# A change to a kernel

A Trainium2 kernel in Tile. Each change is traced through the code before it is run; then its result is given, and at the end why.

## The inputs

From the reference program:

~~~python
D_MODEL = 1024
BATCH = 1
SEQ = 512
DEPTH = 2
CHUNK = 64
Q_BLOCK = 128
HEAD_DIM = 64
D_MIX = D_MODEL
A_HEADS = 6
A_LEFT_CHUNKS = 8
A_REL_MAX = 128
A_NUM_REL = CHUNK + A_REL_MAX
B_HEADS = 5
IDX_HEADS = 8
IDX_DIM = 32
TOPK_MAX = 256
C_HEADS = 5
C_Q_RANK = 384
C_KV_RANK = 256
C_NOPE = 64
C_ROPE = 32
C_V = 64
D_FF = 2816
ROPE_THETA = 10000.0
EPS = 1e-6
NEG = -1e30
A_W = A_HEADS * HEAD_DIM
B_W = B_HEADS * HEAD_DIM
C_W = C_HEADS * C_V
IN_SIZES = (A_W, A_W, A_W, B_W, B_W, B_W, IDX_HEADS * IDX_DIM, IDX_DIM, IDX_HEADS,
            C_Q_RANK, C_KV_RANK, C_ROPE)
D_IN = 3 * A_W + 3 * B_W + IDX_HEADS * IDX_DIM + IDX_DIM + IDX_HEADS + C_Q_RANK + C_KV_RANK + C_ROPE
DEPTH_2 = 1
N_MEM = 256
FOX_HEADS = D_MODEL // HEAD_DIM
FOX_W = FOX_HEADS * HEAD_DIM
SB_HEADS = D_MODEL // HEAD_DIM
SB_W = SB_HEADS * HEAD_DIM
LRU_W = D_MODEL
LRU_BLOCKS = D_MODEL // HEAD_DIM
LRU_BW = LRU_W // LRU_BLOCKS
LRU_CONV = 4
LRU_C = 8.0
MEM_HEADS = 4
MEM_W = MEM_HEADS * MEM_HD
def setup_inputs(seed=0):
    out = dict(first_inputs(seed))
    for name, value in second_inputs(seed + 1).items():
        if name != "x":
            out[name + "_2"] = value
    return out
def setup_inputs(seed=0):
    import zlib
    import numpy as np
    out = dict(_drawn_inputs(seed))
    spreads = {}
    factors = {'ffn1_norm': 3.017,
     'mix_norm': 2.918,
     'a_rel_bias': 4.658,
     'c_q_norm': 8.0,
     'c_kv_norm': 8.0,
     'ffn2_norm': 3.848,
     'attn_norm_g_2': 6.161,
     'mem_norm_g_2': 8.0,
     'fox_q_norm_g_2': 8.0,
     'fox_k_norm_g_2': 8.0,
     'lru_conv_b_2': 4.781,
     'lru_b_a_2': 46.94,
     'lru_b_x_2': 40.879,
     'mem_q_norm_g_2': 8.0,
     'mem_k_norm_g_2': 8.0,
     'b_gate_2': 29.943,
     'ffn_norm_g_2': 14.202,
     'ffn_conv_b_2': 40.447}
    for name, (base, spread) in spreads.items():
        noise = np.random.default_rng([zlib.crc32(name.encode()), seed]).standard_normal(out[name].shape)
        drawn = base * np.exp(spread * noise) if base else spread * noise
        out[name] = __import__('jax').numpy.asarray(drawn.astype(out[name].dtype))
    for name, factor in factors.items():
        out[name] = (out[name] * factor).astype(out[name].dtype)
    return out
~~~

## The kernel

This version passes the check below. Parts that the changes do not touch are left out, as marked.

~~~python
import numpy as np
from contextlib import ExitStack
import concourse.bass as bass
import concourse.tile as tile
from concourse import mybir
import concourse._compat as _compat
def _warn_once_fixed(msg, *args, **kwargs):
    pass
_compat.warn_once_per_call_stack = _warn_once_fixed
_compat.log.warn_once_per_call_stack = _warn_once_fixed
FT = mybir.dt.float32
FR = mybir.dt.float32r
AF = mybir.ActivationFunctionType
OP = mybir.AluOpType
P = 128
S = 512
D = 1024
KD = 8
DFF = 2816
NF = 22
HALVES = ((0, 12), (12, 22))
DEPTH = 2
NEG = -1e30
EPS = 1e-6
A_H, B_H, C_H = 6, 5, 5
OFF = (0, 128, 384, 768)
YAT = ((0, 0), (0, 1), (1, 0), (3, 0), (3, 1), (1, 1), (2, 0), (2, 1))
BANKS = {"pd": 2, "pm": 1, "pa": 2, "pt": 2, "po": 1}
TBUFS = {"tiny": 3, "ta": 5, "t8": 1}
FBUFS = {"f": 4, "g": 2, "fa": 2}
SLOTS = {"hs": 8, "ys": 8, "qk": 4, "v": 4, "e": 2, "pt": 4}
PRM = {}
NPRM = 0
def _prm(name, n):
    global NPRM
    PRM[name] = NPRM
    NPRM += n
for _l in range(DEPTH):
    _prm(f"ffn1_{_l}", 8)
    _prm(f"mix_{_l}", 8)
    _prm(f"ffn2_{_l}", 8)
    _prm(f"cq_{_l}", 3)
    _prm(f"ckv_{_l}", 2)
_prm("final", 8)
for _n, _c in (("attn2", 8), ("memn", 8), ("ffnn2", 8), ("fqg", 1), ("fkg", 1), ("cw", 32), ("cb", 8), ("ba", 8),
               ("bx", 8), ("lam", 8), ("mqg", 2), ("mkg", 2), ("bg", 32), ("fcw", 66), ("fcb", 22), ("bf", 1)):
    _prm(_n, _c)
def _cols(W, cols):
    K = W.shape[0]
    return W[:, cols].reshape(K // P, P, len(cols)).transpose(1, 0, 2).reshape(P, -1)
def _tiles(W, n=P):
    K, N = W.shape
    return np.ascontiguousarray(
        W.reshape(K // P, P, N // n, n).transpose(2, 1, 0, 3).reshape(N // n, P, K // P * n))
def _down(W):
    out = []
    for a, b in HALVES:
        g = (b - a) // 2
        h = W[a * P:b * P].reshape(2, g, P, 8, P).transpose(3, 0, 2, 1, 4).reshape(16, P, g * P)
        out.append(np.ascontiguousarray(h))
    return out
def _rot_table(dim, rows):
    inv = (np.float32(10000.0) ** (-np.arange(0, dim, 2, dtype=np.float32) / np.float32(dim))).astype(np.float32)
    ang = (np.arange(S, dtype=np.float32)[None, :] * inv[:, None]).astype(np.float32)
    c, s = np.cos(ang).astype(np.float32), np.sin(ang).astype(np.float32)
    c = np.concatenate([c, c], 0)
    s = np.concatenate([-s, s], 0)
    r = rows // dim
    return np.tile(c, (r, 1)), np.tile(s, (r, 1))
def layout(i):
    i = {k: np.asarray(v) for k, v in i.items()}
    o = {}
    o["xT"] = np.ascontiguousarray(i["x"][0].T.reshape(KD, P, S))
    pc = []
    for l in range(DEPTH):
        for n in ("ffn1_norm", "mix_norm", "ffn2_norm", "c_q_norm", "c_kv_norm"):
            pc.append(i[n][l].reshape(-1, P).T)
    pc.append(i["final_norm"].reshape(-1, P).T)
    j = {k[:-2]: v[0] if k != "mem_2" else v for k, v in i.items() if k.endswith("_2")}
    for n in ("attn_norm_g", "mem_norm_g", "ffn_norm_g"):
        pc.append(j[n].reshape(-1, P).T)
    for n in ("fox_q_norm_g", "fox_k_norm_g"):
        pc.append(np.tile(j[n], 2)[:, None])
    pc.append(j["lru_conv_w"].reshape(32, P).T)
    for n in ("lru_conv_b", "lru_b_a", "lru_b_x", "lru_lambda", "mem_q_norm_g", "mem_k_norm_g"):
        pc.append(j[n].reshape(-1, P).T)
    pc.append(j["b_gate"].reshape(32, P).T)
    pc.append(j["ffn_conv_w"].reshape(66, P).T)
    pc.append(j["ffn_conv_b"].reshape(22, P).T)
    pc.append(np.concatenate([j["b_forget"], np.zeros(P - 16, np.float32)])[:, None])
    o["prm"] = np.ascontiguousarray(np.concatenate(pc, 1))
    o["memT"] = np.ascontiguousarray(j["mem"][0].T.reshape(KD, P, 256))
    w = j["w_in"]
    at = {"fq": 0, "fk": 1024, "fv": 2048, "ff": 3072, "lx": 3088, "lg": 4112, "sq": 5136, "sk": 6160, "sv": 7184,
          "mq": 8208}
    for n in ("fq", "fk", "lx", "lg", "sq", "sk", "mq"):
        o[f"w2{n}"] = _tiles(w[:, at[n]:at[n] + D])
    for n in ("fv", "sv"):
        v = w[:, at[n]:at[n] + D].reshape(2, 4, P, 4, 256).transpose(3, 0, 2, 1, 4).reshape(8, P, 1024)
        o[f"w2{n}"] = np.ascontiguousarray(v)
    o["w2ff"] = np.ascontiguousarray(_cols(w, np.arange(3072, 3088)))
    o["w2gt"] = _tiles(w[:, 9232:])
    for n in ("a", "x"):
        b = j[f"lru_w_{n}"].reshape(8, 2, 64, 64)
        z = np.zeros((8, P, P), np.float32)
        z[:, :64, :64] = b[:, 0]
        z[:, 64:, 64:] = b[:, 1]
        o[f"w2l{n}_"] = np.ascontiguousarray(z.transpose(1, 0, 2).reshape(P, 1024))
    o["w2mk"] = _tiles(j["w_mem_kv"][:, :D])
    o["w2mv"] = np.ascontiguousarray(
        j["w_mem_kv"][:, D:].reshape(4, 2, P, 2, 512).transpose(3, 0, 2, 1, 4).reshape(8, P, 1024))
    o["w2br"] = np.concatenate([_tiles(j["w_branch"][n]) for n in range(4)])
    o["w2o"] = _tiles(j["w_out"])
    o["w2ug"] = _tiles(j["w_up"][:, :DFF])
    o["w2uv"] = _tiles(j["w_up"][:, DFF:])
    o["w2da"], o["w2db"] = _down(j["w_down"])
    for l in range(DEPTH):
        for f in (1, 2):
            o[f"wg{f}_{l}"] = _tiles(i[f"ffn{f}_w_gate"][l])
            o[f"wu{f}_{l}"] = _tiles(i[f"ffn{f}_w_up"][l])
            o[f"wd{f}a_{l}"], o[f"wd{f}b_{l}"] = _down(i[f"ffn{f}_w_down"][l])
        w = i["w_in"][l]
        r32 = np.arange(32)
        sw = np.concatenate([r32[16:], r32[:16]])
        ar = np.arange
        tl = [ar(2112, 2240), ar(2240, 2368), np.concatenate([2368 + r32, 2368 + sw, 3048 + r32, np.tile(ar(2400, 2408), 4)])]
        tl += [ar(a, a + P) for a in (2408, 2536, 2664, 2792, 2920)]
        tl += [ar(a, a + P) for a in (0, 384, 128, 512, 256, 640)]
        tl += [ar(a, a + P) for a in (1152, 1472, 1280, 1600)] + [np.concatenate([ar(1408, 1472), ar(1728, 1792)])]
        o[f"win_{l}"] = np.ascontiguousarray(np.stack([_cols(w, t) for t in tl]))
        av = w[:, 768:1152].reshape(4, 2, P, 384).transpose(0, 2, 1, 3).reshape(4, P, 768)
        o[f"wav_{l}"] = np.ascontiguousarray(av)
        bv = w[:, 1792:2112].reshape(4, 2, P, 320).transpose(0, 2, 1, 3).reshape(4, P, 640)
        o[f"wbv_{l}"] = np.ascontiguousarray(bv)
        uq = i["c_w_uq"][l]
        hq = []
        for h in range(C_H):
            b = 96 * h
            hq.append(np.concatenate([ar(b, b + 64), b + 64 + r32, b + 64 + sw]))
        o[f"wuq_{l}"] = np.ascontiguousarray(np.stack([_cols(uq, t) for t in hq]))
        ukv = i["c_w_ukv"][l].reshape(256, C_H, 2, 64).transpose(0, 2, 1, 3).reshape(256, 2, 320)
        o[f"wukv_{l}"] = np.ascontiguousarray(ukv.reshape(2, P, 2, 320).transpose(2, 1, 0, 3).reshape(2, P, 640))
        o[f"wo_{l}"] = _tiles(i["w_out"][l])
        rel = np.clip(ar(P)[:, None] + 384 - ar(S)[None, :], -63, 128) + 63
        o[f"rel_{l}"] = np.ascontiguousarray(i["a_rel_bias"][l][:, rel])
    cb, sb = _rot_table(64, P)
    ci, si = _rot_table(32, P)
    c1, s1 = _rot_table(32, 32)
    o["tabs"] = np.stack([cb, sb, ci, si, np.concatenate([c1, s1, c1, s1], 0)])
    e = np.eye(32, dtype=np.float32)
    fold = np.zeros((P, P), np.float32)
    fold[0:32] = np.tile(e, (1, 4))
    fold[32:64] = np.tile(e, (1, 4))
    o["cst"] = np.ascontiguousarray(np.concatenate([np.eye(P, dtype=np.float32), fold], 1))
    return o
class Build:
    def __init__(self, ctx, tc, I):
        self.tc, self.nc, self.I = tc, tc.nc, I
        nc = self.nc
        e = ctx.enter_context
        self.hlp = e(tc.tile_pool(name="hlp", bufs=1))
        self.wp = e(tc.tile_pool(name="wp", bufs=3))
        self.xp = e(tc.tile_pool(name="xp", bufs=1))
        self.fp = e(tc.tile_pool(name="fp", bufs=7))
        self.sp = e(tc.tile_pool(name="sp", bufs=2))
        self.cp = e(tc.tile_pool(name="cp", bufs=1))
        self.np_ = e(tc.tile_pool(name="np_", bufs=1))
        self.tp = e(tc.tile_pool(name="tp", bufs=6))
        self.pp = e(tc.tile_pool(name="pp", bufs=1, space=bass.MemoryType.PSUM))
        self.dp = e(tc.tile_pool(name="dp", bufs=1, space=bass.MemoryType.DRAM))
        self.prm = self.cp.tile([P, NPRM], FT, name="prm")
        nc.sync.dma_start(self.prm, I["prm"])
        self.cst = self.cp.tile([P, 2 * P], FT, name="cst")
        nc.sync.dma_start(self.cst, I["cst"])
        self.ident = self.cst[:, :P]
        sm = self.cp.tile([P, 16], FT, name="sm")
# ... lines 177 to 182 left out
    def consts(self):
        nc = self.nc
        BF = mybir.dt.bfloat16
# ... lines 186 to 189 left out
        self.idb = c.tile([P, P], BF, name="idb")
# ... lines 191 to 194 left out
        self.chm = c.tile([P, P], BF, name="chm")
# ... lines 196 to 199 left out
        self.sbm = c.tile([P, P], BF, name="sbm")
# ... lines 201 to 204 left out
        self.fxm = c.tile([P, P], BF, name="fxm")
# ... lines 206 to 217 left out
    def hl(self, tag):
        return self.hlp.tile([P, 2, S], FR, name=tag, bufs=SLOTS[tag])
    def f(self, tag="f"):
        return self.fp.tile([P, S], FT, name=tag, bufs=FBUFS[tag])
    def mx(self):
        return self.xp.tile([P, S], FT, name="x", bufs=8)
    def ps(self, tag="pd"):
        return self.pp.tile([P, S], FT, name=tag, bufs=BANKS[tag])
    def tiny(self, n=1, tag="tiny"):
        t = self.tp.tile([P, 8], FT, name=tag, bufs=TBUFS[tag])
        return t[:, :n]
    def g(self, name, k=0):
        c = PRM[name] + k
        return self.prm[:, c:c + 1]
    def load_x(self, first):
        for k in range(KD):
            t = self.mx()
            self.nc.sync.dma_start(t, self.I["xT"][k])
            self.x.append(t)
            if first and k in (0, 2):
                self.early.append(self.weights(first.pop(0), D))
    def weights(self, ap, n):
        nc = self.nc
        raw = self.wp.tile([P, 1024], FT, name="raw", bufs=2)
        h = self.wp.tile([P, 1024], FR, name="wh", bufs=4)
        lo = self.wp.tile([P, 1024], FR, name="wl", bufs=4)
        nc.sync.dma_start(raw[:, :n], ap)
        nc.scalar.activation(h[:, :n], raw[:, :n], AF.Copy)
        self.wc += 1
        e = nc.vector if self.wc % 2 else nc.gpsimd
        e.tensor_sub(lo[:, :n], raw[:, :n], h[:, :n].bitcast(FT))
        return h, lo
    def split(self, dst, src, rows=slice(0, P), cols=slice(0, S), eng=None):
        nc = self.nc
        nc.scalar.activation(dst[rows, 0, cols], src, AF.Copy)
        (eng or nc.vector).tensor_sub(dst[rows, 1, cols], src, dst[rows, 0, cols].bitcast(FT))
    def mm3(self, out, wh, wl, xh, xl, start, stop):
        mm = self.nc.tensor.matmul
        mm(out, wh, xh, start=start, stop=False)
        mm(out, wh, xl, start=False, stop=False)
        mm(out, wl, xh, start=False, stop=stop)
    def proj(self, out, w, hs, off=0, m=P, stride=None, start=True, stop=True):
        wh, wl = w
        stride = stride or m
        n = len(hs)
        for k, h in enumerate(hs):
            c = slice(k * stride + off, k * stride + off + m)
            self.mm3(out, wh[:, c], wl[:, c], h[:, 0, :], h[:, 1, :], start and k == 0, stop and k == n - 1)
    def rstd(self, xs, d):
        acc = None
        for x in xs:
            acc = self.square(acc, x)
        pb, y = self.rstd_of(acc, d)
        rb = self.np_.tile([P, S], FT, name="rb", bufs=1)
        self.nc.scalar.activation(rb, pb, AF.Copy)
        return rb, y
    def square(self, acc, x):
        nc = self.nc
        q = self.f("g")[:, :x.shape[-1]]
        nc.scalar.activation(q, x, AF.Square)
        if acc is None:
            return q
        nc.gpsimd.tensor_add(acc, acc, q)
        return acc
    def rstd_of(self, acc, d):
        nc = self.nc
        pt = self.ps("pm")
        for t in range(4):
            nc.tensor.matmul(pt[:, t:t + 1], acc[:, t * P:(t + 1) * P], self.ones[:, 0:1], start=True, stop=True)
        m, y = self.tiny(4), self.np_.tile([P, 8], FT, name="rc", bufs=2)[:, :4]
        nc.vector.tensor_scalar(m, pt[:, 0:4], 1.0 / d, EPS, op0=OP.mult, op1=OP.add)
        self.rsqrt(y, m, 4)
        for t in range(4):
            nc.tensor.transpose(pt[:, t * P:(t + 1) * P], y[:, t:t + 1].to_broadcast([P, P]), self.ident)
        return pt, y
    def rsqrt(self, y, m, n):
        nc = self.nc
        e = self.tiny(n)
        nc.vector.memset(e, -0.5)
        nc.gpsimd.tensor_tensor(y, m, e, op=OP.pow)
        t = self.tiny(n)
        for _ in range(1):
            nc.vector.tensor_mul(t, y, y)
            nc.vector.tensor_mul(t, t, m)
            nc.vector.tensor_scalar(t, t, -0.5, 1.5, op0=OP.mult, op1=OP.add)
            nc.vector.tensor_mul(y, y, t)
    def scaled(self, x, g, tag="hs"):
        nc = self.nc
        t = self.hl(tag)
        nc.scalar.activation(t[:, 0, :], x, AF.Copy, scale=g)
        nc.vector.scalar_tensor_tensor(t[:, 1, :], x, g, t[:, 0, :].bitcast(FT), op0=OP.mult, op1=OP.subtract)
        return t
    def norm(self, name, spill=False):
        hs = [self.scaled(self.x[k], self.g(name, k)) for k in range(KD)]
        rb, rc = self.rstd(self.x, D)
        if spill:
            self.xd = self.dp.tile([KD, P, S], FT, name="xd", bufs=2)
            for k in range(KD):
                self.nc.sync.dma_start(self.xd[k], self.x[k])
        return hs, rb, rc
    def add_back(self, n, po):
        t = self.f("fa")
        self.nc.sync.dma_start(t, self.xd[n])
        self.x[n] = self.mx()
        self.nc.vector.tensor_add(self.x[n], t, po)
    def hidden_tag(self, n):
        return "ys" if n < 8 else "qk" if n < 12 else "v" if n < 16 else "e" if n < 18 else "pt"
    def ffn(self, f, l):
        nc, I = self.nc, self.I
        hs, rb, _ = self.norm(f"ffn{f}_{l}")
# ... lines 328 to 353 left out
    def head(self, q, k, rows, bias, v, sub, y, mask=None, tmp=None):
        nc = self.nc
        st = self.sp.tile([P, 1280], FT, name="st")
# ... lines 357 to 371 left out
    def stick(self, q, k, rows, v, sub, y, tmp):
        nc = self.nc
        st = self.sp.tile([P, 1280], FT, name="st")
# ... lines 375 to 388 left out
    def mix_values(self, st, v, sub, y, tmp):
        nc = self.nc
        po = self.ps("po")
        for j in range(4):
            pt = self.ps("pt")
            for i in range(j, 4):
                nc.tensor.transpose(pt[:, i * P:(i + 1) * P], st[:, OFF[i] + j * P:OFF[i] + (j + 1) * P], self.ident)
            w = self.hl("pt") if j != 3 else w1
            if j == 1:
                w1 = w
# ... lines 399 to 402 left out
    def packed(self, j):
        return slice(0, P) if j == 3 else slice(j * P, S)
    def vview(self, v):
        return v.rearrange("p a b -> p (a b)").rearrange("p (j h x d) -> p j h x d", j=4, h=2, x=2)
    def pv(self, po, v, j, sub, w, c, start, stop):
        va = v.rearrange("p a b -> p (a b)")
        o = j * 256 + sub * P
        b = self.packed(j)
        self.nc.tensor.matmul(po[:, c], va[:, o:o + P], w[:, 0, b], start=start, stop=False)
        self.nc.tensor.matmul(po[:, c], va[:, o:o + P], w[:, 1, b], start=False, stop=stop)
    def fold(self, po, y, tmp):
        t = self.f("fa") if tmp is None else tmp
        self.nc.scalar.activation(t[0:64], po[64:128], AF.Copy)
        self.nc.vector.tensor_add(y, po[0:64], t[0:64])
    def values(self, ps, vs, t, rc, heads, off=0):
        nc = self.nc
        for p, v in enumerate(vs):
            nh = min(2, heads - 2 * p)
            src = ps[:, off + p * P:off + p * P + nh * 64].rearrange("p (h d) -> p h d", d=64)
            vv = self.vview(v)
            nc.scalar.activation(vv[:, t, :nh, 0, :], src, AF.Copy, scale=rc)
            nc.vector.scalar_tensor_tensor(vv[:, t, :nh, 1, :], src, rc, self.vview(v.bitcast(FT))[:, t, :nh, 0, :],
                                           op0=OP.mult, op1=OP.subtract)
    def tokens(self, hs, ws, wn, kg, n, done, nt=4):
        K = len(hs)
        for t in range(nt):
            out = self.ps()
            c = slice(t * P, (t + 1) * P)
            for k in range(K):
                wh, wl = ws[k // kg]
                o = (k % kg) * wn
                self.mm3(out[:, :n], hs[k][:, 0, c], hs[k][:, 1, c], wh[:, o:o + n], wl[:, o:o + n],
                         k == 0, k == K - 1)
            done(t, out)
    def rope(self, ps, rb, scale, tab, r, rows=slice(0, P), tag="qk", src=None):
# ... lines 438 to 451 left out
    def plain(self, ps, rb, scale):
        nc = self.nc
        f = self.f()
        nc.vector.scalar_tensor_tensor(f, ps, scale, rb, op0=OP.mult, op1=OP.mult)
        t = self.hl("qk")
        self.split(t, f, eng=nc.gpsimd)
        return t
    def table(self, k):
        t = self.mx()
        self.nc.sync.dma_start(t, self.I["tabs"][k])
        return t
    def out_tile(self, y):
        t = self.hl("ys")
        self.split(t, y, eng=self.nc.gpsimd)
        return t
    def mix(self, l):
        nc, I = self.nc, self.I
        hs, rb, rc = self.norm(f"mix_{l}", spill=True)
        ci, si, tk = (self.table(k) for k in (2, 3, 4))
        win = I[f"win_{l}"]
        def tile_of(n):
            w = self.weights(win[n], D)
            ps = self.ps()
            self.proj(ps, w, hs)
            return ps
        yslots = {}
        def yout(head):
            t, s = divmod(head, 2)
            a, b = YAT[t]
            if a not in yslots:
                yslots[a] = self.hlp.tile([P, 2, S], FT, name="ys", bufs=SLOTS["ys"])
            return yslots[a][64 * s:64 * s + 64, b, :]
        qi = [self.rope(tile_of(n), rb, 1.0, (ci, si), 16, tag="pt") for n in range(2)]
        ps = tile_of(2)
        f, g, kr = self.f(), self.f("g"), self.mx()
        nc.vector.tensor_mul(f, ps, rb)
        nc.sync.dma_start(g[96:112], f[80:96])
        nc.sync.dma_start(g[112:128], f[64:80])
        pk, pw = self.ps("pm"), self.ps("pa")
        for t in range(4):
            nc.tensor.transpose(pw[:, 8 * t:8 * t + 8], f[96:104, t * P:(t + 1) * P], self.ident[96:104, 96:104])
        iw = self.np_.tile([P, 4, 16], FT, name="iw").rearrange("p a b -> p (a b)")
        nc.vector.tensor_scalar(iw[:, :32], pw[:, :32], 0.0625, None, op0=OP.mult)
        nc.vector.tensor_mul(f[0:96], f[0:96], tk[0:96])
        nc.tensor.matmul(pk, self.cst[:64, P:2 * P], f[:64], start=True, stop=True)
        ki = self.hl("pt")
        self.split(ki, pk)
        nc.gpsimd.tensor_mul(g[96:128], g[96:128], tk[96:128])
        nc.scalar.activation(g[64:96], g[96:128], AF.Copy)
        nc.gpsimd.tensor_add(kr[64:96], f[64:96], g[64:96])
        cq, ckv = [], []
        acc = None
        for n in range(3):
            f = self.f()
            nc.vector.tensor_mul(f, tile_of(3 + n), rb)
            cq.append(self.scaled(f, self.g(f"cq_{l}", n), "ys"))
            acc = self.square(acc, f)
        rq, _ = self.rstd_of(acc, 384)
        mq, rk = self.mx(), self.mx()
        nc.vector.tensor_scalar(mq[0:64], rq[0:64], 96.0 ** -0.5, None, op0=OP.mult)
        nc.vector.scalar_tensor_tensor(mq[64:128], rq[64:128], 96.0 ** -0.5, tk[64:128], op0=OP.mult, op1=OP.mult)
        acc = None
        for n in range(2):
            f = self.f()
            nc.vector.tensor_mul(f, tile_of(6 + n), rb)
            ckv.append(self.scaled(f, self.g(f"ckv_{l}", n), "ys"))
            acc = self.square(acc, f)
        pb, rkc = self.rstd_of(acc, 256)
        nc.scalar.activation(rk, pb, AF.Copy)
        sel = [None] + [self.mx() for _ in range(3)]
        def scores(i):
            n = (i + 1) * P
            t = slice(i * P, (i + 1) * P)
            sc = sel[i][:, :n]
            for h in range(8):
                r = slice(32 * (h % 4), 32 * (h % 4) + 32)
                q = qi[h // 4]
                ps = self.ps("pa")
                self.mm3(ps[:, :n], q[r, 0, t], q[r, 1, t], ki[r, 0, :n], ki[r, 1, :n], True, True)
                e = self.f("fa")
                nc.scalar.activation(e[:, :n], ps[:, :n], AF.Relu)
                if h:
                    nc.vector.scalar_tensor_tensor(sc, e[:, :n], iw[:, 8 * i + h:8 * i + h + 1], sc, op0=OP.mult, op1=OP.add)
                else:
                    nc.vector.tensor_scalar(sc, e[:, :n], iw[:, 8 * i + h:8 * i + h + 1], None, op0=OP.mult)
            nc.vector.memset(sc[0:64, n - 64:n], NEG)
        def topk():
            for i in range(1, 4):
                sc = sel[i][:, :(i + 1) * P]
                for _ in range(16):
                    m8 = self.tiny(8, "t8")
                    nc.vector.max(m8, sc)
                    nc.vector.match_replace(sc, m8, sc, -3e38)
                    yield
                nc.vector.tensor_scalar(sc, sc, -2e38, NEG, op0=OP.is_gt, op1=OP.mult)
        rounds = topk()
        def some(n):
            for _ in range(n):
                next(rounds, None)
        for i in range(1, 4):
            scores(i)
        wa = [self.weights(I[f"wav_{l}"][g], 768) for g in range(4)]
        av = [self.hl("v") for _ in range(3)]
        self.tokens(hs, wa, 384, 2, 384, lambda t, p: self.values(p, av, t, rc[:, t:t + 1], A_H))
        wkn = wv = cv = None
        def chunked(p):
            q = self.plain(tile_of(8 + 2 * p), rb, 0.125)
            k = self.plain(tile_of(9 + 2 * p), rb, 1.0)
            for s in range(2):
                bt = self.mx()
                nc.sync.dma_start(bt, I[f"rel_{l}"][2 * p + s])
                nc.gpsimd.memset(bt[0:64, 448:512], NEG)
                self.head(q, k, slice(64 * s, 64 * s + 64), lambda i: bt[:, S - (i + 1) * P:], av[p], s, yout(2 * p + s))
        kn = {}
        def latent(h):
            p, s = divmod(h, 2)
            if p not in kn:
                m = P if p < 2 else 64
                kn[p] = self.ps()
                self.proj(kn[p][:m], wkn, ckv, off=p * P, m=m, stride=320)
            k = self.hl("qk")
            f = self.f()
            a = slice(64 * s, 64 * s + 64)
            nc.vector.tensor_mul(f[0:64], kn[p][a], rk[a])
            nc.sync.dma_start(f[64:96], kr[64:96])
            self.split(k, f[0:96], rows=slice(0, 96), eng=nc.gpsimd)
            w = self.weights(I[f"wuq_{l}"][h], 384)
            pq = self.ps()
            self.proj(pq, w, cq)
            f, g = self.f(), self.f("g")
            nc.vector.tensor_mul(f, pq, mq)
            nc.scalar.activation(g[64:96], f[96:128], AF.Copy)
            nc.vector.tensor_add(f[64:96], f[64:96], g[64:96])
            q = self.hl("qk")
            self.split(q, f[0:96], rows=slice(0, 96), eng=nc.gpsimd)
            self.head(q, k, slice(0, 96), lambda i: self.zero.to_broadcast([P, (i + 1) * P]), cv[p], s, yout(11 + h),
                      mask=self.chm)
        def sparse(p):
            r = slice(0, P if p < 2 else 64)
            psq = tile_of(14 + 2 * p)
            q = self.rope(psq, rb, 0.125, (cb, sb), 32, r)
            if p < 2:
                k = self.rope(tile_of(15 + 2 * p), rb, 1.0, (cb, sb), 32, r)
            else:
                k = self.rope(psq, rb, 1.0, (cb, sb), 32, r, src=slice(64, 128))
            for s in range(2 if p < 2 else 1):
                self.head(q, k, slice(64 * s, 64 * s + 64),
                          lambda i: sel[i][:, :(i + 1) * P] if i else self.zero.to_broadcast([P, P]),
                          bv[p], s, yout(6 + 2 * p + s), mask=lambda i: None if i else self.chm)
        chunked(0)
        some(4)
        wkn = self.weights(I[f"wukv_{l}"][0], 640)
        wv = self.weights(I[f"wukv_{l}"][1], 640)
        cv = [self.hl("v"), self.hl("e"), self.hl("e")]
        self.tokens(ckv, [wv], 320, 2, 320, lambda t, p: self.values(p, cv, t, rkc[:, t:t + 1], C_H))
        chunked(1)
        some(8)
        chunked(2)
        some(8)
        for h in range(C_H):
            latent(h)
            some(8 if h < 4 else 48)
        cb, sb = self.table(0), self.table(1)
        wb = [self.weights(I[f"wbv_{l}"][g], 640) for g in range(4)]
        bv = [self.hl("v") for _ in range(3)]
        self.tokens(hs, wb, 320, 2, 320, lambda t, p: self.values(p, bv, t, rc[:, t:t + 1], B_H))
        for p in range(3):
            sparse(p)
        ys = [self.hl("hs") for _ in range(KD)]
        order = (0, 1, 2, 6, 7, 3, 4, 5)
        for k in order:
            a, b = YAT[k]
            self.split(ys[k], yslots[a][:, b, :])
        po = {}
        w = {}
        def part(n, ks):
            if n not in po:
                w[n] = self.weights(I[f"wo_{l}"][n], D)
                po[n] = self.ps("pa" if n == 2 else "pd")
            for k in ks:
                c = slice(k * P, (k + 1) * P)
                self.mm3(po[n], w[n][0][:, c], w[n][1][:, c], ys[k][:, 0, :], ys[k][:, 1, :], k == 0, k == 5)
        for n in range(3):
            part(n, order[:-1])
        for n in range(3):
            part(n, order[-1:])
            self.add_back(n, po[n])
        for n in range(3, KD):
            part(n, order)
            self.add_back(n, po[n])
    def final_norm(self):
        nc = self.nc
        gfa = self.prm[:, PRM["attn2"]:PRM["attn2"] + 8]
        nc.vector.tensor_mul(gfa, gfa, self.prm[:, PRM["final"]:PRM["final"] + 8])
        hs, a1, a2 = [], None, None
        for k in range(KD):
            hs.append(self.scaled(self.x[k], gfa[:, k:k + 1]))
            a1 = self.square(a1, self.x[k])
            q = self.f()
            nc.scalar.activation(q, self.x[k], AF.Square, scale=self.g("final", k))
            if k:
                nc.vector.tensor_add(a2, a2, q)
            else:
                a2 = q
        pt = self.ps("pm")
        for t in range(4):
            c = slice(t * P, (t + 1) * P)
            nc.tensor.matmul(pt[:, t:t + 1], a1[:, c], self.ones[:, 0:1], start=True, stop=True)
            nc.tensor.matmul(pt[:, 4 + t:5 + t], a2[:, c], self.ones[:, 0:1], start=True, stop=True)
        m, y = self.tiny(8), self.np_.tile([P, 8], FT, name="rc", bufs=2)
        nc.vector.tensor_scalar(m[:, 0:4], pt[:, 0:4], 1.0 / D, EPS, op0=OP.mult, op1=OP.add)
        nc.vector.tensor_scalar(m[:, 4:8], pt[:, 4:8], 1.0 / D, None, op0=OP.mult)
        nc.vector.scalar_tensor_tensor(m[:, 4:8], m[:, 0:4], EPS, m[:, 4:8], op0=OP.mult, op1=OP.add)
        self.rsqrt(y, m, 8)
        rb = self.np_.tile([P, S], FT, name="rb", bufs=1)
        for t in range(4):
            nc.tensor.transpose(pt[:, t * P:(t + 1) * P], y[:, 4 + t:5 + t].to_broadcast([P, P]), self.ident)
        nc.scalar.activation(rb, pt, AF.Copy)
        pt, r1 = self.ps("pm"), self.f()
        for t in range(4):
            nc.tensor.transpose(pt[:, t * P:(t + 1) * P], y[:, t:t + 1].to_broadcast([P, P]), self.ident)
        nc.scalar.activation(r1, pt, AF.Copy)
        self.xd = self.dp.tile([KD, P, S], FT, name="xd", bufs=2)
        for k in range(KD):
            nc.vector.scalar_tensor_tensor(self.x[k], self.x[k], self.g("final", k), r1, op0=OP.mult, op1=OP.mult)
            nc.sync.dma_start(self.xd[k], self.x[k])
        return hs, rb, y[:, 4:8]
    def col_rms(self, fs, sel, d, n):
        acc = None
        for f in fs:
            acc = self.square(acc, f)
        return self.col_sum_rms(acc, sel, d, n)
    def col_sum_rms(self, acc, sel, d, n, bank="pm"):
        nc = self.nc
        nt = acc.shape[-1] // P
        pt = self.pb = self.ps(bank)
        for t in range(nt):
            nc.tensor.matmul(pt[:, n * t:n * t + n], acc[:, t * P:(t + 1) * P], sel, start=True, stop=True)
        m, y = self.tiny(nt * n), self.np_.tile([P, 8], FT, name="cr", bufs=2)[:, :nt * n]
        nc.vector.tensor_scalar(m, pt[:, :nt * n], 1.0 / d, EPS, op0=OP.mult, op1=OP.add)
        self.rsqrt(y, m, nt * n)
        return y
    def col_bcast(self, y, n, nt=4):
        nc = self.nc
        pb = self.pb
        if n > 1:
            w = self.f("fa")
            nc.vector.tensor_copy(w.rearrange("p (a d) -> p a d", d=P // n)[:, :nt * n],
                                  y.unsqueeze(2).to_broadcast([P, nt * n, P // n]))
        for t in range(nt):
            src = w[:, t * P:(t + 1) * P] if n > 1 else y[:, t:t + 1].to_broadcast([P, P])
            nc.tensor.transpose(pb[:, t * P:(t + 1) * P], src, self.ident)
        return pb
    def qknorm(self, ps, rb, gain):
        nc = self.nc
        f = self.f()
        nc.vector.tensor_mul(f, ps, rb)
        y = self.col_rms([f], self.bones, 64, 2)
        pb = self.col_bcast(y, 2)
        nc.vector.scalar_tensor_tensor(f, pb, gain, f, op0=OP.mult, op1=OP.mult)
        t = self.hl("qk")
        self.split(t, f, eng=nc.gpsimd)
        return t
    def vgroup(self, hs, name, grp, rc):
        w = [self.weights(self.I[name][2 * grp + q], 1024) for q in range(2)]
        vs = [self.hl("v") for _ in range(2)]
        self.tokens(hs, w, 256, 4, 256, lambda t, p: self.values(p, vs, t, rc[:, t:t + 1], 4))
        return vs
    def branch(self, n, ys, hs, rb, last=False):
        nc, I = self.nc, self.I
        for d in range(KD):
            w = self.weights(I["w2gt"][8 * n + d], D)
            pg = self.ps()
            self.proj(pg, w, hs)
            t = self.f()
            nc.vector.tensor_mul(t, pg, rb)
            nc.scalar.activation(t, t, AF.Sigmoid, bias=self.g("bg", 8 * n + d))
            w = self.weights(I["w2br"][8 * n + d], D)
            pb = self.ps()
            self.proj(pb, w, ys)
            nc.vector.tensor_mul(t, pb, t)
            if self.started:
                m = self.f("g")
                nc.sync.dma_start(m, self.md[d])
                nc.gpsimd.tensor_add(t, t, m)
            if last:
                z = self.hl("qk" if d < 4 else "pt")
                self.split(z, t)
                self.ms.append(z)
            else:
                nc.sync.dma_start(self.md[d], t)
        self.started = True
    def conv(self, out, x, taps, b):
        nc = self.nc
        n = len(taps)
        nc.vector.tensor_scalar(out, x, taps[n - 1], b, op0=OP.mult, op1=OP.add)
        for d in range(1, n):
            nc.vector.scalar_tensor_tensor(out[:, d:], x[:, :S - d], taps[n - 1 - d], out[:, d:],
                                           op0=OP.mult, op1=OP.add)
    def fox(self, hs, rb, rc):
        nc, I = self.nc, self.I
# ... lines 753 to 769 left out
        dc = self.dp.tile([16, S], FT, name="dc")
        nc.sync.dma_start(dc, cum)
        rings = {n: [self.mx() for _ in range(2)] for n in ("bt", "fb", "y", "fold")}
        fq = self.np_.tile([P, 4, 16], FT, name="iw")
        nc.scalar.activation(fq.rearrange("p a b -> p (a b)"), pq[:, :64], AF.Copy)
        ys = []
# ... lines 776 to 789 left out
                def bias(i):
                    t = rings["bt"][i % 2]
                    n = (i + 1) * P
                    nc.gpsimd.tensor_scalar(t[:, :n], fb[:, :n], -1.0, fq[:, i, h:h + 1], op0=OP.mult, op1=OP.add)
                    return t[:, :n]
# ... lines 795 to 798 left out
    def lru(self, hs, rb, rc):
        nc, I = self.nc, self.I
        wa = self.weights(I["w2la_"], D)
        wx = self.weights(I["w2lx_"], D)
        ys = []
        for d0 in range(0, KD, 2):
            xcs = self.sp.tile([P, 1280], FT, name="st")
# ... lines 806 to 851 left out
        self.branch(1, ys, hs, rb)
    def sb(self, hs, rb, rc):
        nc, I = self.nc, self.I
        rings = {n: [self.mx() for _ in range(2)] for n in ("y", "fold")}
        ys = []
        for p in range(8):
# ... lines 858 to 866 left out
            for s in range(2):
                self.stick(qk[0], qk[1], slice(64 * s, 64 * s + 64), vs[p % 2], s, y[64 * s:64 * s + 64],
                           rings["fold"][s])
            ys.append(self.out_tile(y))
        self.branch(2, ys, hs, rb, last=True)
    def memnorm(self):
        nc, I = self.nc, self.I
        M = 256
        hs, acc = [], None
        for k in range(0, KD, 2):
            x = self.f("fa")
            nc.sync.dma_start(x.rearrange("p (a b) -> p a b", a=2), I["memT"][k:k + 2].rearrange("a p b -> p a b"))
            t = self.hl("qk")
            for a in range(2):
                o = slice(a * M, a * M + M)
                g = self.g("memn", k + a)
                nc.scalar.activation(t[:, 0, o], x[:, o], AF.Copy, scale=g)
                nc.vector.scalar_tensor_tensor(t[:, 1, o], x[:, o], g, t[:, 0, o].bitcast(FT),
                                               op0=OP.mult, op1=OP.subtract)
                hs.append(t[:, :, o])
            if k == 0:
                qs = self.sp.tile([P, 1280], FT, name="st")
                acc = qs[:, :S]
                nc.scalar.activation(acc, x, AF.Square)
            else:
                nc.scalar.activation(qs[:, S:2 * S], x, AF.Square)
                nc.gpsimd.tensor_add(acc, acc, qs[:, S:2 * S])
        nc.gpsimd.tensor_add(acc[:, :M], acc[:, :M], acc[:, M:])
        y = self.col_sum_rms(acc[:, :M], self.ones[:, 0:1], D, 1, "po")
        pb = self.col_bcast(y, 1, 2)
        rb = self.f("fa")
        nc.scalar.activation(rb[:, :M], pb[:, :M], AF.Copy)
        return hs, rb, y
    def memkv(self, hs, rb, y):
        nc, I = self.nc, self.I
        M = 256
        mk = []
        for h in range(4):
            fs = []
            for d in range(2):
                w = self.weights(I["w2mk"][2 * h + d], D)
                ps = self.ps()
                self.proj(ps[:, :M], w, hs)
                f = self.f()[:, :M]
                nc.vector.tensor_mul(f, ps[:, :M], rb[:, :M])
                fs.append(f)
            qs = self.sp.tile([P, 1280], FT, name="st")
            nc.scalar.activation(qs[:, :M], fs[0], AF.Square)
            nc.scalar.activation(qs[:, M:2 * M], fs[1], AF.Square)
            nc.vector.tensor_add(qs[:, :M], qs[:, :M], qs[:, M:2 * M])
            yk = self.col_sum_rms(qs[:, :M], self.ones[:, 0:1], 256, 1, "po")
            pb = self.col_bcast(yk, 1, 2)
            t = self.hl("v")
            for d in range(2):
                nc.vector.scalar_tensor_tensor(fs[d], pb[:, :M], self.g("mkg", d), fs[d], op0=OP.mult, op1=OP.mult)
                self.split(t, fs[d], cols=slice(d * M, d * M + M))
            mk.append(t)
        mv = []
        for c in range(2):
            ws = [self.weights(I["w2mv"][4 * c + g], 1024) for g in range(4)]
            ps = [self.ps() for _ in range(2)]
            for k in range(KD):
                wh, wl = ws[k // 2]
                o = slice((k % 2) * 512, (k % 2) * 512 + 512)
                for t in range(2):
                    a = slice(t * P, (t + 1) * P)
                    self.mm3(ps[t], hs[k][:, 0, a], hs[k][:, 1, a], wh[:, o], wl[:, o], k == 0, k == KD - 1)
            row = []
            for t in range(2):
                v = self.hl("pt" if c == 0 else "e")
                nc.scalar.activation(v[:, 0, :], ps[t], AF.Copy, scale=y[:, t:t + 1])
                nc.vector.scalar_tensor_tensor(v[:, 1, :], ps[t], y[:, t:t + 1], v[:, 0, :].bitcast(FT),
                                               op0=OP.mult, op1=OP.subtract)
                row.append(v)
            mv.append(row)
        self.mk, self.mv = mk, mv
    def mem(self, hs, rb, rc):
        nc, I = self.nc, self.I
        M = 256
        ys = []
        for h in range(4):
            fs = []
            for d in range(2):
                w = self.weights(I["w2mq"][2 * h + d], D)
                ps = self.ps()
                self.proj(ps, w, hs)
                f = self.f()
                nc.vector.tensor_mul(f, ps, rb)
                fs.append(f)
            yq = self.col_rms(fs, self.ones[:, 0:1], 256, 1)
            pb = self.col_bcast(yq, 1)
            qs = []
            for d in range(2):
                nc.vector.scalar_tensor_tensor(fs[d], pb, self.gq8[:, 1 + d:2 + d], fs[d], op0=OP.mult, op1=OP.mult)
                t = self.hl("qk")
                self.split(t, fs[d], eng=nc.gpsimd)
                qs.append(t)
            st = self.sp.tile([P, 1280], FT, name="st")
            for i in range(4):
                ps = self.ps("pa")
                t = slice(i * P, (i + 1) * P)
                for d in range(2):
                    o = slice(d * M, d * M + M)
                    k = self.mk[h]
                    self.mm3(ps[:, :M], qs[d][:, 0, t], qs[d][:, 1, t], k[:, 0, o], k[:, 1, o], d == 0, d == 1)
                mn, sm = self.tiny(1, "ta"), self.tiny(1, "ta")
                nc.vector.tensor_reduce(mn, ps[:, :M], axis=mybir.AxisListType.X, op=OP.min)
                c = slice(i * M, i * M + M)
                nc.scalar.activation(st[:, c], ps[:, :M], AF.Exp, bias=mn, scale=-1.0, accum_out=sm)
                nc.vector.reciprocal(sm, sm)
                nc.gpsimd.tensor_scalar(st[:, c], st[:, c], sm, 0.0, op0=OP.mult, op1=OP.add)
            W = []
            for t in range(2):
                pt = self.ps("pt")
                for i in range(4):
                    nc.tensor.transpose(pt[:, i * P:(i + 1) * P], st[:, i * M + t * P:i * M + (t + 1) * P], self.ident)
                w = self.hl("pt")
                self.split(w, pt)
                W.append(w)
            for d in range(2):
                po = self.ps("po")
                o = (h % 2) * M + d * P
                for t in range(2):
                    v = self.mv[h // 2][t]
                    self.mm3(po, v[:, 0, o:o + P], v[:, 1, o:o + P], W[t][:, 0, :], W[t][:, 1, :], t == 0, t == 1)
                y = self.hl("ys")
                self.split(y, po)
                ys.append(y)
        self.branch(3, ys, hs, rb)
    def block2(self, which="mem,fox,lru,sb", norm=False):
        nc = self.nc
        which = which.split(",")
        self.started, self.ms = False, []
        self.md = self.dp.tile([KD, P, S], FT, name="md")
        if norm:
            hs, rb, rc = self.final_norm()
        else:
            hs, rb, rc = self.norm("attn2", spill=True)
        if "mem" in which:
            self.memkv(*self.memnorm())
        for n in which:
            getattr(self, n)(hs, rb, rc)
        po, w = {}, {}
        def part(n, ks):
            if n not in po:
                w[n] = self.weights(self.I["w2o"][n], D)
                po[n] = self.ps("pa" if n in (2, 3) else "pd")
            for k in ks:
                c = slice(k * P, (k + 1) * P)
                self.mm3(po[n], w[n][0][:, c], w[n][1][:, c], self.ms[k][:, 0, :], self.ms[k][:, 1, :], k == 0, k == 7)
        for n in range(3):
            part(n, range(7))
        for n in range(KD):
            part(n, range(7, 8) if n < 3 else range(8))
            self.add_back(n, po[n])
    def ffn2(self):
        nc, I = self.nc, self.I
        hs, rb, _ = self.norm("ffnn2")
        for half, (a, b) in enumerate(HALVES):
            hid = []
            for n in range(a, b):
                wg = self.weights(I["w2ug"][n], D)
                pg = self.ps()
                self.proj(pg, wg, hs)
                wu = self.weights(I["w2uv"][n], D)
                pu = self.ps("pa")
                self.proj(pu, wu, hs)
                ga, s, u = self.f(), self.f("g"), self.f()
                nc.vector.tensor_mul(s, pg, rb)
# ... lines 1036 to 1043 left out
            kg = (b - a) // 2
            wd = I["w2da" if half == 0 else "w2db"]
            for n in range(KD):
                po = self.ps()
                for q in range(2):
                    w = self.weights(wd[2 * n + q], kg * P)
                    self.proj(po, w, hid[q * kg:(q + 1) * kg], start=q == 0, stop=q == 1)
                nc.vector.tensor_add(self.x[n], self.x[n], po)
FULL = (("ffn", 1, 0), ("mix", 0), ("ffn", 2, 0), ("ffn", 1, 1), ("mix", 1), ("ffn", 2, 1), ("block2", "mem,fox,lru,sb", True),
        ("ffn2",))
def body(ctx, tc, I, O, stages=FULL):
    b = Build(ctx, tc, I)
    b.load_x([I["wg1_0"][0], I["wu1_0"][0]] if stages[0] == ("ffn", 1, 0) else [])
    b.consts()
    for st in stages:
        getattr(b, st[0])(*st[1:])
    for k in range(KD):
        tc.nc.sync.dma_start(O["out"][k], b.x[k])
def kernel(**inputs):
# ... lines 1063 to 1065 left out
    arrays, I = {}, {}
    for name, a in layout(inputs).items():
        arrays[f"in_{name}_dram"] = a
        I[name] = nc.dram_tensor(f"in_{name}_dram", a.shape, FT, kind="ExternalInput").ap()
    O = {"out": nc.dram_tensor("out_0_dram", (KD, P, S), FT, kind="ExternalOutput").ap()}
# ... lines 1071 to 1073 left out
    r = run_bass_kernel_spmd(nc, [arrays], core_ids=[0])
    return np.ascontiguousarray(r.results[0]["out_0_dram"].reshape(D, S).T[None])
~~~

## The check

Each version is built for the chip and then run in the instruction-level simulator with its race detector on. The run must end, and the outputs must be finite and agree with the reference within bounds. A version can fail by a data race, a semaphore race, a deadlock, NaN or inf, wrong values, a read of memory that it has not written, or a refusal by the build. The simulator fills memory that was never written with NaN and refuses most reads of bytes that still belong to an earlier tile. Tile gives a tile its slot at its first write; tiles of one tag take their slots in the order in which the code first writes them, while other ready work may be reordered; a deadlock over slots is found when the kernel is built.

## Change 1, to the kernel above

~~~diff
--- before.py
+++ after.py
@@ -499,25 +499,6 @@
         nc.gpsimd.tensor_mul(g[96:128], g[96:128], tk[96:128])
         nc.scalar.activation(g[64:96], g[96:128], AF.Copy)
         nc.gpsimd.tensor_add(kr[64:96], f[64:96], g[64:96])
-        cq, ckv = [], []
-        acc = None
-        for n in range(3):
-            f = self.f()
-            nc.vector.tensor_mul(f, tile_of(3 + n), rb)
-            cq.append(self.scaled(f, self.g(f"cq_{l}", n), "ys"))
-            acc = self.square(acc, f)
-        rq, _ = self.rstd_of(acc, 384)
-        mq, rk = self.mx(), self.mx()
-        nc.vector.tensor_scalar(mq[0:64], rq[0:64], 96.0 ** -0.5, None, op0=OP.mult)
-        nc.vector.scalar_tensor_tensor(mq[64:128], rq[64:128], 96.0 ** -0.5, tk[64:128], op0=OP.mult, op1=OP.mult)
-        acc = None
-        for n in range(2):
-            f = self.f()
-            nc.vector.tensor_mul(f, tile_of(6 + n), rb)
-            ckv.append(self.scaled(f, self.g(f"ckv_{l}", n), "ys"))
-            acc = self.square(acc, f)
-        pb, rkc = self.rstd_of(acc, 256)
-        nc.scalar.activation(rk, pb, AF.Copy)
         sel = [None] + [self.mx() for _ in range(3)]
         def scores(i):
             n = (i + 1) * P
@@ -550,6 +531,25 @@
                 next(rounds, None)
         for i in range(1, 4):
             scores(i)
+        cq, ckv = [], []
+        acc = None
+        for n in range(3):
+            f = self.f()
+            nc.vector.tensor_mul(f, tile_of(3 + n), rb)
+            cq.append(self.scaled(f, self.g(f"cq_{l}", n), "ys"))
+            acc = self.square(acc, f)
+        rq, _ = self.rstd_of(acc, 384)
+        mq, rk = self.mx(), self.mx()
+        nc.vector.tensor_scalar(mq[0:64], rq[0:64], 96.0 ** -0.5, None, op0=OP.mult)
+        nc.vector.scalar_tensor_tensor(mq[64:128], rq[64:128], 96.0 ** -0.5, tk[64:128], op0=OP.mult, op1=OP.mult)
+        acc = None
+        for n in range(2):
+            f = self.f()
+            nc.vector.tensor_mul(f, tile_of(6 + n), rb)
+            ckv.append(self.scaled(f, self.g(f"ckv_{l}", n), "ys"))
+            acc = self.square(acc, f)
+        pb, rkc = self.rstd_of(acc, 256)
+        nc.scalar.activation(rk, pb, AF.Copy)
         wa = [self.weights(I[f"wav_{l}"][g], 768) for g in range(4)]
         av = [self.hl("v") for _ in range(3)]
         self.tokens(hs, wa, 384, 2, 384, lambda t, p: self.values(p, av, t, rc[:, t:t + 1], A_H))
@@ -604,17 +604,24 @@
         wv = self.weights(I[f"wukv_{l}"][1], 640)
         cv = [self.hl("v"), self.hl("e"), self.hl("e")]
         self.tokens(ckv, [wv], 320, 2, 320, lambda t, p: self.values(p, cv, t, rkc[:, t:t + 1], C_H))
+        latent(0)
+        some(4)
+        latent(1)
+        some(4)
         chunked(1)
         some(8)
-        chunked(2)
-        some(8)
-        for h in range(C_H):
-            latent(h)
-            some(8 if h < 4 else 48)
-        cb, sb = self.table(0), self.table(1)
         wb = [self.weights(I[f"wbv_{l}"][g], 640) for g in range(4)]
         bv = [self.hl("v") for _ in range(3)]
         self.tokens(hs, wb, 320, 2, 320, lambda t, p: self.values(p, bv, t, rc[:, t:t + 1], B_H))
+        latent(2)
+        some(6)
+        latent(3)
+        some(6)
+        chunked(2)
+        some(8)
+        latent(4)
+        some(48)
+        cb, sb = self.table(0), self.table(1)
         for p in range(3):
             sparse(p)
         ys = [self.hl("hs") for _ in range(KD)]
@@ -998,12 +1005,14 @@
         which = which.split(",")
         self.started, self.ms = False, []
         self.md = self.dp.tile([KD, P, S], FT, name="md")
+        if "mem" in which:
+            mn = self.memnorm()
         if norm:
             hs, rb, rc = self.final_norm()
         else:
             hs, rb, rc = self.norm("attn2", spill=True)
         if "mem" in which:
-            self.memkv(*self.memnorm())
+            self.memkv(*mn)
         for n in which:
             getattr(self, n)(hs, rb, rc)
         po, w = {}, {}
~~~

### Trace

1. The diff, in order.
 - Hunk 1 removes the cq/ckv block after the `kr` write. Tags: `raw`/`wh`/`wl`, `f`, `g`, `ys`, `x` (mq, rk), `rc`, `tiny`, PSUM `pd` and `pm`.
 - Hunk 2 puts that block back after `scores(1..3)` and before `wa`.
 - Hunk 3 reorders heads: latent(0), latent(1), chunked(1), then `wb`, `bv` and their `tokens`, then latent(2), latent(3), chunked(2), latent(4), the tables and sparse. Tags, among others: `wh`/`wl`/`raw`, `v`, `e`, `qk`, `ys`, `x`, `pd`. The counts given to `some` change.
 - Hunk 4 calls `memnorm` before `final_norm`/`norm`. Tags, among others: `fa`, `qk`, `st`, `cr`, PSUM `po`.

2. Hunks 1 and 2: names. Does anything between the old and new places read `cq`, `ckv`, `mq`, `rk`, `rq` or `rkc`? `sel` and `scores` read `qi`, `ki`, `iw` and `sel`. The first readers are the cv `tokens` (`ckv`, `rkc`) and `latent`, both later. `tk` is read by the block and stays live until then. `rc` from `norm` and `rkc` share the two-slot tag `rc`. Creations are norm's rc, rstd_of(384)'s y and rstd_of(256)'s y. The 384 one dies after its transposes, so the third takes its slot while norm's `rc` stays. The order of creation is unchanged. Names close.

3. Hunks 1 and 2: tag `x`, 8 slots. First writes are now ci, si, tk, kr, sel1, sel2, sel3, mq, rk. ci and si die after the two index ropes. When mq is written, tk, kr and three sel are live: 5 + mq + rk = 7. tk then dies, leaving 6. `chunked` needs two `bt` tiles at once at most: 6 + 2 = 8. In latent(4), kr, mq and rk end, and the two tables follow: 3 + 2 = 5. It fits.

4. Tag `pt`, 4 slots: qi[0], qi[1] and ki are live through scores(3). The moved block takes no `pt` tile, and heads begin after the scores in code order. This closes.

5. Tag `ys`, 8 slots. cq 3 + ckv 2 = 5. yslots keys: chunked(0) gives heads 0 and 1, t=0, a=0. latent(0) gives head 11, t=5, (1,1), so a=1. latent(1) gives head 12, t=6, a=2. chunked(1) gives t=1, a=0 again; chunked(2) gives t=2, a=1 again. That totals 5 + 3 = 8. a=3 is first written in sparse(0), after latent(4) has made the last read of cq and ckv. It fits exactly.

6. Hunk 3: are the top-k rounds complete before `sparse`? `topk` yields 3 x 16 = 48 times, and the 49th `next` runs the final threshold. The new counts are 4+4+4+8+6+6+8+48 = 88, all before sparse(0). Complete.

7. Tag `v`, 4 slots. av takes 3 and cv[0] takes 1; cv[1] and cv[2] are tag `e`. The new order writes bv (3 tiles) after chunked(1). Dead by then: av[0] (chunked 0), av[1] (chunked 1), and cv[0] (latent 0 and 1, p=0). av[2] waits for chunked(2). 1 + 3 = 4. The early latents exist for this, and it fits.

8. Tag `pd`, 2 banks. `kn[p] = self.ps()` holds a bank from latent(2p) to latent(2p+1). The pairs 0,1 and 2,3 remain adjacent apart from `some`, which uses no PSUM. Within a latent, `pq` takes the other bank. No `tile_of` or `tokens` falls inside a pair. This closes.

9. Tags `wh` and `wl`, 4 slots each: `h = self.wp.tile([P, 1024], FR, name="wh", bufs=4)`. Which weights are live when `wb` is loaded?
 - `wkn = self.weights(I[f"wukv_{l}"][0], 640)` is loaded once, after chunked(0).
 - Its reader is `self.proj(kn[p][:m], wkn, ckv, off=p * P, m=m, stride=320)`, run when `p not in kn`: at latent(0), latent(2) and latent(4). Its last read is in latent(4).
 - `wv` is dead after the cv tokens. The weights of latent(0), latent(1) and chunked(1) each die after their projection.
 So at `wb`, wkn holds one slot and three are free. Formerly `wb` came after all five latents, with wkn dead and four free.

10. Does `wb` need four at once? `self.tokens(hs, wb, 320, 2, 320, ...)`: K=8, kg=2, nt=4. Trip t=0 reads ws[0] for k=0,1, ws[1] for k=2,3, ws[2] for k=4,5 and ws[3] for k=6,7. Trip t=1 starts again at ws[0]; trip t=3 reads ws[0] at k=0,1 and ws[3] at k=6,7. wb[0] is therefore released only after t=3, and wb[3] must be written before t=0, k=6. All four must coexist, and with wkn that makes five tiles in four slots.

11. Could reordering free wkn first? Its release waits for the kn[2] projection in latent(4), and for kn[1] in latent(2). kn[1] and kn[2] are `pd` tiles whose first writes come after those of the four `out = self.ps()` tiles of the wb tokens. Tiles of one tag are first written in code order, so kn[1] must follow the outs of t=1..3. With two banks, out t=2 needs out t=0 released, which needs its matmul at k=7, which reads wb[3]. latent(2)'s own `wuq` weights also come after wb[3] in tag `wh`. The loop is:
 - wb[3] waits for a slot from wkn or wb[0..2];
 - wb[0..2] wait for token trip t=3, which waits for wb[3];
 - wkn waits for kn[2], which waits behind the token outs, which wait for wb[3].
 Nothing else owns a slot in `wh`. The cycle is closed, and `wl` has the same one.

12. Does an earlier use avoid or precede this? `wa` is loaded before wkn exists: four tiles in four slots. wkn + wv is 2. wkn + one projection weight is 2. `wb` in the first mix layer is the first place to reach five.

13. Hunk 4, briefly. memnorm holds four `qk` tiles, one `fa` (rb) and one `cr`. final_norm's printed code takes `hs`, `f`, `g`, `rc`, `rb` and `pm`, with no `qk` and no `fa`. memkv reads the four `qk` tiles before `mem` allocates any. `memnorm` reads gain `memn`, while final_norm rewrites only the `attn2` columns. No fault here.

14. Omitted lines of `head`, `rope`, `mix_values` and `__init__` do not bear on the `wh` count; `weights`, `tokens`, `latent` and the order of calls are all printed. The over-subscription holds on every schedule and is met when slots are assigned, before any simulated run. The forecast is a slot deadlock: `wkn` is kept alive across the four-tile `wb` group.

Verdict before the run: it deadlocks (chance of passing: 3 in 100).

### Result

The version deadlocked.

~~~text
DeadlockException: Deadlock detected!
Tile hs_5642 (needed by I-5650, InstActivation from kernel.py::252) is waiting for a slot of tag 'hs' (without tag= or offset=, a tile's tag is its name) of pool 'hlp' (bufs=8); all of that tag's slots are held by hs_2566, hs_2569, hs_2572, hs_2575, hs_2578, hs_2581, hs_2584, hs_2587.
Tile wh_4211 (needed by I-4214, InstActivation from kernel.py::245) is waiting for a slot of tag 'wh' (without tag= or offset=, a tile's tag is its name) of pool 'wp' (bufs=4); all of that tag's slots are held by wh_3610, wh_4193, wh_4199, wh_4205.
Tile raw_4486 (needed by I-4489, InstDMACopy from kernel.py::244) is waiting for a slot of tag 'raw' (without tag= or offset=, a tile's tag is its name) of pool 'wp' (bufs=2); all of that tag's slots are held by raw_4210, raw_4356.
Tile x_5013 (needed by I-5014, InstDMACopy from kernel.py::461) is waiting for a slot of tag 'x' (without tag= or offset=, a tile's tag is its name) of pool 'xp' (bufs=8); all of that tag's slots are held by x_2779, x_2799, x_2800, x_2801, x_3109, x_3110, x_4682, x_4763.
Tile pd_4281 (needed by I-4282, InstMatmult from kernel.py::256) is waiting for a slot of tag 'pd' (without tag= or offset=, a tile's tag is its name) of pool 'pp' (bufs=2); all of that tag's slots are held by pd_4219, pd_4250.
If the tiles on a line above must be live at the same time, raise bufs= for their tag or give some of them another tag.
  line 1080, in kernel: with tile.TileContext(nc, schedule_with_timeline_sim=True) as tc:
~~~

## Trying a fix

Steps 9 to 11 found it. In tag `wh`, wh_4211 is wb[3]; wh_3610 is `wkn`, and wh_4193, wh_4199 and wh_4205 are wb[0..2]. On the `pd` line, pd_4219 and pd_4250 are the outs ahead of pd_4281. `wkn` must not span the `wb` group.

~~~diff
--- before.py
+++ after.py
@@ -569,4 +569,5 @@
                 m = P if p < 2 else 64
                 kn[p] = self.ps()
+                wkn = self.weights(I[f"wukv_{l}"][0], 640)
                 self.proj(kn[p][:m], wkn, ckv, off=p * P, m=m, stride=320)
             k = self.hl("qk")
@@ -601,5 +602,4 @@
         chunked(0)
         some(4)
-        wkn = self.weights(I[f"wukv_{l}"][0], 640)
         wv = self.weights(I[f"wukv_{l}"][1], 640)
         cv = [self.hl("v"), self.hl("e"), self.hl("e")]
~~~

Each pair of latents now loads `wkn` afresh and releases it after its `kn` projection, so `wb` finds four free slots in `wh` and `wl`. The two extra loads per mix layer take the slots in code order, each before its `wuq` load. The counts of `x`, `ys`, `v` and `pd` stay as traced, with `x` and `ys` exactly full. The remaining risk is a second fault in those full tags or in the moved `memnorm`, which looks small. Chance of passing: 86 in 100.

The patched version passed the check.

The run confirms that the build now finds slots and that the outputs agree; the patched version was not run on a chip. The patch cures the fault: `wkn` no longer spans the `wb` group, and the head order and both moved blocks stay. It gives up the single load, so the same 640 columns are loaded and split three times per mix layer, with only one piece read each time. No run tested the moved `memnorm` or the moved `cq` block alone.

## Why change 1 failed

A tile keeps its slot until its last reader, since a release depends on all of the tile's accessors; that is how Tile releases slots. That tiles of a tag are first written in code order comes from the check's stated rules. Before the change, `wb` was loaded after all five latents, so the last read of `wkn` already stood in front of the group, and `wa` was loaded before `wkn` existed.

On a chip. The build stops while the instructions are being ordered, so no program exists and nothing reaches a chip.

The trace in hindsight. The forecast was right, and steps 9 to 11 decided it.

Step 3's sum of 6 + 2 = 8 for tag `x` matches the eight printed holders. Step 14 sets aside the unseen lines of `head` and `rope` for the `wh` count; the printed holders support that. The patched version keeps the moved block, the head order and the early `memnorm`, and it passed, so the counts closed in steps 2 to 8 and 13 hold together for the check, though no run tested one hunk alone.

To carry over. When a group of weight loads that must all be live together is moved ahead of later users of an earlier load, count that earlier tile as live to its last reader. Then compare the total with the tag's `bufs`, and check whether those readers wait behind the group, through the order of that tag or of another or through data.
